# A change to a kernel

A Trainium2 kernel in raw Bass. Each change is traced through the code before it is run; then its result is given, and at the end why.

## The inputs

From the reference program:

~~~python
D_MODEL = 1024
BATCH = 1
SEQ = 1024
DEPTH = 1
DEC_BATCH = 1
DEC_SEQ = 64
PAST_LEN = 128
CHUNK = 64
D_CONV = D_MODEL
CONV_W = 31
D_GMLP = D_MODEL
GMLP_CHUNK = 128
GMLP_GROUPS = 8
GMLP_GW = D_GMLP // GMLP_GROUPS
N_HEADS = 8
HEAD_DIM = 128
N_KV = 2
GQA_G = N_HEADS // N_KV
IDX_HEADS = 8
IDX_DIM = 64
TOPK_MAX = 256
Q_BLOCK = 128
D_FF = 4 * D_MODEL
N_BRANCH = 3
EPS = 1e-6
IN_SPLIT = (2 * D_CONV, 2 * D_GMLP, N_HEADS * HEAD_DIM, N_KV * HEAD_DIM, N_KV * HEAD_DIM,
            IDX_HEADS * IDX_DIM, IDX_DIM, IDX_HEADS, N_BRANCH * D_MODEL)
IN_COLS = 2 * D_CONV + 2 * D_GMLP + N_HEADS * HEAD_DIM + 2 * N_KV * HEAD_DIM + IDX_HEADS * IDX_DIM + IDX_DIM + IDX_HEADS + N_BRANCH * D_MODEL
kernel_name = 'hybrid_stream_conv_gmlp_dsa_step'
_drawn_inputs = setup_inputs
def setup_inputs(seed: int = 0) -> dict:
    key = jax.random.key(seed)
    ks = iter(jax.random.split(key, 40))
    nrm = lambda shape, scale: scale * jax.random.normal(next(ks), shape, jnp.float32)
    D = D_MODEL
    return {
        'x_prompt': nrm((BATCH, SEQ, D), 1.0),
        'x_sample': nrm((DEC_BATCH, DEC_SEQ, D), 1.0),
        'c_prompt': nrm((BATCH, D), 1.0),
        'c_sample': nrm((DEC_BATCH, D), 1.0),
        'cache_k': nrm((DEPTH, DEC_BATCH, PAST_LEN, N_KV, HEAD_DIM), 1.0),
        'cache_v': nrm((DEPTH, DEC_BATCH, PAST_LEN, N_KV, HEAD_DIM), 1.0),
        'cache_kidx': nrm((DEPTH, DEC_BATCH, PAST_LEN, IDX_DIM), 1.0),
        'cache_conv': nrm((DEPTH, DEC_BATCH, CONV_W - 1, D_CONV), 0.5),
        'w_ada': nrm((DEPTH, D, 6 * D), 0.5 * D ** -0.5),
        'b_ada': nrm((DEPTH, 6 * D), 0.1),
        'g_norm1': 1.0 + nrm((DEPTH, D), 0.05),
        'w_in': nrm((DEPTH, D, IN_COLS), D ** -0.5),
        'w_dw': nrm((DEPTH, CONV_W, D_CONV), CONV_W ** -0.5),
        'b_dw': nrm((DEPTH, D_CONV), 0.02),
        'ln_c_g': 1.0 + nrm((DEPTH, D_CONV), 0.05),
        'ln_c_b': nrm((DEPTH, D_CONV), 0.02),
        'w_pa': nrm((DEPTH, D_CONV, D), D_CONV ** -0.5),
        'ln_v_g': 1.0 + nrm((DEPTH, D_GMLP), 0.05),
        'ln_v_b': nrm((DEPTH, D_GMLP), 0.02),
        'w_s': nrm((DEPTH, GMLP_GROUPS, GMLP_CHUNK, GMLP_CHUNK), GMLP_CHUNK ** -0.5),
        'b_s': 1.0 + nrm((DEPTH, GMLP_GROUPS, GMLP_CHUNK), 0.1),
        'w_pb': nrm((DEPTH, D_GMLP, D), D_GMLP ** -0.5),
        'g_q': 1.0 + nrm((DEPTH, HEAD_DIM), 0.05),
        'g_k': 1.0 + nrm((DEPTH, HEAD_DIM), 0.05),
        'w_pc': nrm((DEPTH, N_HEADS * HEAD_DIM, D), (N_HEADS * HEAD_DIM) ** -0.5),
        'w_o': nrm((DEPTH, D, D), D ** -0.5),
        'g_norm2': 1.0 + nrm((DEPTH, D), 0.05),
        'w_1': nrm((DEPTH, D, D_FF), D ** -0.5),
        'b_1': nrm((DEPTH, D_FF), 0.02),
        'w_2': nrm((DEPTH, D_FF, D), D_FF ** -0.5),
        'b_2': nrm((DEPTH, D), 0.02),
    }
def setup_inputs(seed=0):
    import zlib
    import numpy as np
    out = dict(_drawn_inputs(seed))
    spreads = {}
    factors = {'cache_k': 3.787,
     'cache_v': 2.789,
     'b_dw': 8.0,
     'ln_c_g': 8.0,
     'ln_c_b': 32.914,
     'ln_v_b': 2.909,
     'b_s': 4.396,
     'g_q': 8.0,
     'b_1': 6.128,
     'b_2': 47.329,
     'g_norm2': 3.456}
    for name, (base, spread) in spreads.items():
        noise = np.random.default_rng([zlib.crc32(name.encode()), seed]).standard_normal(out[name].shape)
        drawn = base * np.exp(spread * noise) if base else spread * noise
        out[name] = __import__('jax').numpy.asarray(drawn.astype(out[name].dtype))
    for name, factor in factors.items():
        out[name] = (out[name] * factor).astype(out[name].dtype)
    return out
~~~

## The kernel

This version passes the check below. Parts that the changes do not touch are left out, as marked.

~~~python
from contextlib import ExitStack
import concourse.bass as bass
from concourse import mybir
ALU = mybir.AluOpType
ACT = mybir.ActivationFunctionType
AX_X = mybir.AxisListType.X
F32 = mybir.dt.float32
F32R = mybir.dt.float32r
I32 = mybir.dt.int32
P = 128
D = 1024
KT = D // P
SEQ, DEC, PAST = 1024, 64, 128
TT = SEQ // P
CH = 3
CW = 364
NT = CH * CW
TOK = SEQ + DEC
# ... lines 19 to 23 left out
IH, IDIM = 8, 64
# ... lines 25 to 47 left out
N_U = N_GATE + 3 * KT
N_VG = N_U + KT
N_PC = N_VG + KT
# ... lines 51 to 56 left out
R_GN1, R_BDW, R_LCG, R_LCB, R_LVG, R_LVB, R_GN2, R_B2 = (KT * i for i in range(8))
# ... lines 58 to 60 left out
R_N = R_GK + 1
# ... lines 62 to 77 left out
def wait(eng, sem, value):
    if isinstance(value, int) and value <= 0:
        return
    eng.wait_ge(sem, value)
class Order:
    def __init__(self, eng, sem):
        self.eng, self.sem, self.n = eng, sem, 0
    def mark(self, ins):
        self.n += 1
        ins.then_inc(self.sem, 1)
    def settle(self):
        self.eng.wait_ge(self.sem, self.n)
def hybrid_stream_step(nc, x_prompt, x_sample, c_prompt, c_sample, cache_k, cache_v, cache_kidx, cache_conv,
# ... lines 91 to 93 left out
                       new_k_s, new_v_s, new_ki_s, new_conv_s, new_gv_s):
    with ExitStack() as ctx:
        def sem(name):
            return ctx.enter_context(nc.semaphore(name))
        base = 16640
        at = [base]
        def put(name, shape, dt=F32, offset=None):
            size = 4
            for s in shape[1:]:
                size *= s
            if offset is None:
                offset = at[0]
                at[0] += (size + 31) // 32 * 32
            return nc.alloc_sbuf_tensor_at(name, shape, dt, offset=offset)
        o_xa = at[0]
        xa = put("xa", [P, 2, KT, NT], F32R)
# ... lines 110 to 115 stand in the diff
        score = put("score", [P, SW])
        o_ap = at[0]
        apad = put("apad", [P, KT, APW])
        xT = put("xT", [P, KT, NT], offset=o_ap)
        qiT = put("qiT", [P, IH * IDIM // P, NT], offset=o_ap)
        kiT = put("kiT", [P, NKEY], offset=o_ap + 4 * (IH * IDIM // P) * NT)
        zT = put("zT", [P, KT, NT], offset=o_ap)
        probs1 = put("probs1", [P, G, SEQ], offset=o_ap)
        kT = put("kT", [P, NKV, NKEY])
        vtok = put("vtok", [P, TT + 2, NKV * DH])
        at[0] = max(at[0], o_b + 8 * KT * NT)
# ... lines 127 to 129 left out
        st = put("st", [P, 5, (TT + 1) * P])
        ident = put("ident", [P, P])
        mean_d = put("mean_d", [P, P])
        mean_h = put("mean_h", [P, P])
        o_dist = at[0]
        dist = put("dist", [P, SEQ])
        dist01 = put("dist01", [P, 3 * P])
        wmT = put("wmT", [P, KT, P])
# ... lines 138 to 142 left out
        par = put("par", [P, R_N])
# ... lines 144 to 154 left out
        one = put("one", [P, 1])
# ... lines 156 to 168 left out
        acc = ctx.enter_context(nc.psum_tensor("acc", [P, 2, CH, 512], F32))
        aux = ctx.enter_context(nc.psum_tensor("aux", [P, 2, 512], F32))
        xT_d = nc.dram_tensor("xT_d", [P, KT, NT], F32).ap()
        gate_d = nc.dram_tensor("gate_d", [3 * KT, P, NT], F32).ap()
        u_d = nc.dram_tensor("u_d", [KT, P, NT], F32).ap()
        q_d = nc.dram_tensor("q_d", [H, P, NT], F32).ap()
        ya_d = nc.dram_tensor("ya_d", [KT, P, NT], F32).ap()
        yb_d = nc.dram_tensor("yb_d", [KT, P, NT], F32).ap()
        m_d = nc.dram_tensor("m_d", [KT, P, NT], F32).ap()
        w_load = [sem("w_load0"), sem("w_load1")]
        w_hi, w_split = sem("w_hi"), sem("w_split")
        prod = sem("prod")
        ev_act = sem("ev_act")
        ev_dve = sem("ev_dve")
        o_dve, o_pool = sem("o_dve"), sem("o_pool")
        par_ld, par_tr, par_ok = sem("par_ld"), sem("par_tr"), sem("par_ok")
        ones_ok, iota_ok, dist_ok = sem("ones_ok"), sem("iota_ok"), sem("dist_ok")
        x_ld = [sem(f"x_ld{i}") for i in range(3)]
        x_tr, x_eva, x_evd, xs_d = sem("x_tr"), sem("x_eva"), sem("x_evd"), sem("xs_d")
# ... lines 188 to 194 stand in the diff
        kw_tr, kw_ev, ki_ok = sem("kw_tr"), sem("kw_ev"), sem("ki_ok")
        kc_ld, kc_tr, kc_ev = sem("kc_ld"), sem("kc_tr"), sem("kc_ev")
        cv_ld = sem("cv_ld")
        ws_ld, ws_tr, ws_eva, ws_evd, ws_ok = (sem(n) for n in ("ws_ld", "ws_tr", "ws_eva", "ws_evd", "ws_ok"))
# ... lines 199 to 207 left out
        kv_tr, kv_ev, k_out, q_st, out_dma = sem("kv_tr"), sem("kv_ev"), sem("k_out"), sem("q_st"), sem("out_dma")
        ln_sq, ln_mm, ln_mean, ln_var, ln_rt, ln_ok = (sem(n) for n in (
            "ln_sq", "ln_mm", "ln_mean", "ln_var", "ln_rt", "ln_ok"))
        lnc_c, lnc_n, lnc_s = sem("lnc_c"), sem("lnc_n"), sem("lnc_s")
# ... lines 212 to 218 stand in the diff
        pt_tr, pt_eva, pt_evd, pv_mm = sem("pt_tr"), sem("pt_eva"), sem("pt_evd"), sem("pv_mm")
        o_hi, o_lo = sem("o_hi"), sem("o_lo")
        g_ld, br_ld, m_st = ([sem(f"{n}{j}") for j in range(2)] for n in ("g_ld", "br_ld", "m_st"))
        br_hi, br_lo, mp_ld, m_ok, m_hi, m_lo = (sem(n) for n in ("br_hi", "br_lo", "mp_ld", "m_ok", "m_hi", "m_lo"))
# ... lines 223 to 231 left out
        def stage(i, n=NT, p=P):
            return st[0:p, i, 0:n]
        def chunks(ap):
            return ap.rearrange("p (c n) -> p c n", c=CH)
        def product(s, m=P):
            return acc[0:m, s, :, 0:CW]
# ... lines 238 to 245 left out
        def dist_of(t):
            first = SEQ - P - P * (1 if t == TT else t)
# ... lines 248 to 355 left out
        def _(pool):
            own = Order(pool, o_pool)
            own.mark(nc.gpsimd.memset(ident[:, :], 0.0))
            nc.gpsimd.memset(mean_d[:, :], 1.0 / D).then_inc(ones_ok, 1)
# ... lines 360 to 363 left out
            nc.gpsimd.memset(xT[:, :, TOK:NT], 0.0).then_inc(ones_ok, 1)
# ... lines 365 to 367 left out
            def split_tile(n, count, s, m=P, k=KT):
                pool.wait_ge(w_load[s], 16 * count)
                wait(pool, prod, n - 1)
                part = raw[:, s, 0:k, 0:m]
                nc.gpsimd.tensor_tensor(whi[:, s, 0:k, 0:m], part, one[:, 0:1].unsqueeze(2).broadcast_to([P, k, m]),
                                        ALU.mult).then_inc(w_hi, 1)
                pool.wait_ge(w_hi, n + 1)
                nc.gpsimd.tensor_tensor(wlo[:, s, 0:k, 0:m], part, whi[:, s, 0:k, 0:m].bitcast(F32),
                                        ALU.subtract).then_inc(w_split, 1)
# ... lines 377 to 380 left out
            def lo_parts(x, first):
                for k in range(KT):
                    pool.wait_ge(h_hi, first + k + 1)
                    nc.gpsimd.tensor_tensor(x[:, 1, k, :], stage(1 + 3 * (k % 2)), x[:, 0, k, :].bitcast(F32),
                                            ALU.subtract).then_inc(h_lo, 1)
# ... lines 386 to 389 left out
            nc.gpsimd.affine_select(out=wmT[:, :, :], in_=wmT[:, :, :], compare_op=ALU.is_ge, fill=0.0,
                                    base=0, pattern=[[0, KT], [1, P]], channel_multiplier=-1).then_inc(ws_ok, 1)
            with pool.Fori(0, (N_GLU - 1) // 2) as i:
# ... lines 393 to 396 left out
            with pool.Fori(0, KT) as i:
                for j in range(2):
                    split_pair(N_GLU + 2, i, j)
                pool.wait_ge(ev_act, 2 * i + (N_GLU + 2))
                nc.gpsimd.tensor_tensor(apad[:, bass.ds(i, 1), HIST:HIST + SEQ], st[:, 2:3, 0:SEQ],
                                        st[:, 3:4, 0:SEQ], ALU.mult)
                nc.gpsimd.tensor_tensor(apad[:, bass.ds(i, 1), APW - DEC:APW], st[:, 2:3, SEQ:TOK],
                                        st[:, 3:4, SEQ:TOK], ALU.mult).then_inc(glu_done, 1)
            with pool.Fori(0, (N_VG - N_GATE) // 2) as i:
                for j in range(2):
                    split_pair(N_GATE + 2, i, j)
# ... lines 408 to 415 stand in the diff
                pool.wait_ge(rs_ok, i + 1)
                part = probs(a, h)
                nc.gpsimd.tensor_scalar(part, part, ri[0:part.shape[0], i % H:i % H + 1], None, ALU.mult).then_inc(pr_ok, 1)
            for b, (n0, x) in enumerate(((N_PC + 2, xb), (N_PB + 2, xa))):
                with pool.Fori(0, KT // 2) as i:
                    for j in range(2):
                        pool.wait_ge(br_hi, 2 * i + (KT * b + j + 1))
                        nc.gpsimd.tensor_tensor(x[:, 1, bass.ds(2 * i + j, 1), :], st[:, 2 + j:3 + j, 0:NT],
                                                x[:, 0, bass.ds(2 * i + j, 1), :].bitcast(F32),
                                                ALU.subtract).then_inc(br_lo, 1)
                        split_pair(n0, i, j)
            with pool.Fori(0, KT // 2) as i:
                for j in range(2):
                    pool.wait_ge(m_hi, 2 * i + (j + 1))
                    nc.gpsimd.tensor_tensor(xb[:, 1, bass.ds(2 * i + j, 1), :], st[:, 4:5, 0:NT],
                                            xb[:, 0, bass.ds(2 * i + j, 1), :].bitcast(F32),
                                            ALU.subtract).then_inc(m_lo, 1)
# ... lines 433 to 435 left out
            with pool.Fori(0, KT // 2) as i:
                for j in range(2):
                    pool.wait_ge(sq_ok, 2 * i + (KT + j + 1))
                    pool.wait_ge(sq_add, 2 * i + (j + 1))
                    nc.gpsimd.tensor_tensor(stage(2), stage(2), stage(j), ALU.add).then_inc(sq_add, 1)
                    split_pair(N_WO + 2, i, j)
            lo_parts(xb, KT)
            def hidden_lo(m, j):
                pool.wait_ge(f_hi, m + 1)
                nc.gpsimd.tensor_tensor(xf[:, 1, j, :], stage(2 + j % 2), xf[:, 0, j, :].bitcast(F32),
                                        ALU.subtract).then_inc(f_lo, 1)
# ... lines 447 to 465 left out
        def _(act):
# ... lines 467 to 469 left out
            for t in range(TT + 1):
                act.wait_ge(x_tr, 2 * t + 1)
                r = rows(t)
                nc.scalar.activation(xT[:, 0:4, P * t:P * t + r],
                                     aux[:, 0, 0:4 * r].rearrange("p (k n) -> p k n", k=4), ACT.Copy).then_inc(x_eva, 1)
            def rms_and_hi(src, x, first):
                for k in range(KT):
                    wait(act, sq_mm, first + max(k - 1, 0))
                    nc.scalar.activation(stage(k % 2), src[:, k, :], ACT.Square).then_inc(sq_ok, 1)
                act.wait_ge(sq_mm, first + KT)
                root_and_hi(x, first)
            def root_and_hi(x, first):
                nc.scalar.activation(chunks(stage(2)), product(1), ACT.Sqrt, bias=eps[:, 0:1]).then_inc(rt_ok, 1)
                for k in range(KT):
                    act.wait_ge(h_ok, first + k + 1)
                    nc.scalar.activation(x[:, 0, k, :], stage(1 + 3 * (k % 2)), ACT.Copy).then_inc(h_hi, 1)
# ... lines 486 to 507 left out
            def qk_tile(n, s, idx):
                act.wait_ge(prod, n + 1)
                wait(act, qk_ok, idx)
                nc.scalar.activation(chunks(stage(0)), product(s), ACT.Copy)
                nc.scalar.activation(chunks(stage(1)), product(s), ACT.Square).then_inc(ev_act, 1)
                for c in range(CH):
                    act.wait_ge(qk_mm, CH * idx + (c + 1))
                    nc.scalar.activation(st[:, 2, CW * c:CW * (c + 1)], aux[:, c % 2, 0:CW], ACT.Sqrt,
                                         bias=eps[:, 0:1]).then_inc(qk_rt, 1)
            for j in range(NKV):
                qk_tile(N_KV + j, (N_KV + j) % 2, j)
                act.wait_ge(kv_ev, CH * (j + 1))
                act.dma_start(new_k_p[0, 0, :, j, :].rearrange("(t p) d -> p t d", p=P),
                              st[:, 4, 0:SEQ].rearrange("p (t d) -> p t d", t=TT)).then_inc(k_out, 16)
                act.dma_start(new_k_s[0, 0, :, j, :], st[0:DEC, 4, SEQ:SEQ + DH]).then_inc(k_out, 16)
            for j in range(NKV):
                n = N_KV + NKV + j
                act.wait_ge(prod, n + 1)
                act.wait_ge(qk_ok, NKV)
                wait(act, kv_tr, CH * (NKV + j) if j else 0)
                nc.scalar.activation(chunks(stage(0)), product(n % 2), ACT.Copy).then_inc(ev_act, 1)
            act.wait_ge(kv_ev, CH * 2 * NKV)
            act.dma_start(new_v_p[0, 0].rearrange("(t p) n d -> p t (n d)", p=P), vtok[:, 0:TT, :]).then_inc(out_dma, 16)
            act.dma_start(new_v_s[0, 0].rearrange("j n d -> j (n d)"), vtok[0:DEC, TT + 1, :]).then_inc(out_dma, 16)
# ... lines 532 to 540 left out
            for i, (t, c, w, h) in enumerate(SCORES):
                act.wait_ge(sc_mm, i + 1)
                wait(act, sc_add, i - 1)
# ... lines 544 to 546 left out
            with act.Fori(0, KT) as i:
                act.wait_ge(prod, 2 * i + (N_GLU + 1))
                act.wait_ge(glu_done, i + 1)
                nc.scalar.activation(chunks(stage(2)), product(N_GLU % 2), ACT.Copy).then_inc(ev_act, 1)
                act.wait_ge(prod, 2 * i + (N_GLU + 2))
                nc.scalar.activation(chunks(stage(3)), product((N_GLU + 1) % 2), ACT.Sigmoid).then_inc(ev_act, 1)
            act.wait_ge(sc_add, NSC)
            def gate_pair(i):
                for j in range(2):
                    act.wait_ge(prod, 2 * i + (N_GATE + 1 + j))
                    wait(act, gate_st[j], 16 * i)
                    nc.scalar.activation(chunks(stage(j)), product((N_GATE + j) % 2), ACT.Sigmoid).then_inc(ev_act, 1)
                    act.wait_ge(ev_act, 2 * i + (N_GATE + 1 + j))
# ... lines 560 to 562 left out
            with act.Fori(1, 3 * KT // 2) as i:
                gate_pair(i)
            with act.Fori(0, KT // 2) as i:
                for j in range(2):
                    act.wait_ge(prod, 2 * i + (N_U + 1 + j))
                    act.wait_ge(gate_st[j], 16 * i + 16 * 3 * KT // 2)
                    nc.scalar.activation(chunks(stage(j)), product((N_U + j) % 2), ACT.Gelu_apprx_tanh).then_inc(ev_act, 1)
                    act.wait_ge(ev_act, 2 * i + (N_U + 1 + j))
                    act.dma_start(u_d[bass.ds(2 * i + j, 1)].rearrange("a p n -> p (a n)"), stage(j)).then_inc(gate_st[j], 16)
            for j in range(2):
                act.wait_ge(gate_st[j], 16 * 4 * KT // 2)
            act.wait_ge(ada_mm, ADA1 + MODS - MOD1)
            act.dma_start(bs_row[:, :, :], b_s[0:1]).then_inc(bs_ld, 16)
            def layer_norm_stats(src, nth):
                first = KT * nth
# ... lines 578 to 584 stand in the diff
                act.wait_ge(ln_var, nth + 1)
                nc.scalar.activation(stage(4), stage(3), ACT.Sqrt, bias=eps[:, 0:1]).then_inc(ln_rt, 1)
            act.wait_ge(conv_ok, KT)
            act.wait_ge(tail_ev, 4)
            act.dma_start(new_conv_p[0, 0], st[0:HIST, 4, 0:D]).then_inc(tl_st, 16)
            act.dma_start(new_conv_s[0, 0], st[0:HIST, 3, 0:D]).then_inc(tl_st, 16)
            layer_norm_stats(apad, 0)
            act.wait_ge(iota_ok, 1)
            nc.scalar.activation(dist[:, :], dist[:, :], ACT.Abs).then_inc(dist_ok, 1)
            def swish_pair(i):
                for j in range(2):
                    act.wait_ge(lnc_n, 2 * i + (j + 1))
                    nc.scalar.activation(stage(j), stage(j), ACT.Silu, bias=par[:, bass.ds(2 * i + (R_LCB + j), 1)],
                                         scale=par[:, bass.ds(2 * i + (R_LCG + j), 1)]).then_inc(lnc_s, 1)
                    act.wait_ge(lnc_s, 2 * i + (j + 1))
# ... lines 600 to 633 stand in the diff
                    act.wait_ge(lg_mm, H * (t - 1))
                act.dma_start((qt, qt2)[t % 2][:, :, 0:rows(t)],
                              q_d[:, :, P * t:P * t + rows(t)].rearrange("h p n -> p h n")).then_inc(q_ld[t % 2], 16)
            load_q(0)
            load_q(1)
            def attended(a):
# ... lines 640 to 642 left out
                nc.scalar.activation(xa[:, 0, G * n:G * n + G, P * t:P * t + r],
                                     acc[:, n, 2, 0:G * r].rearrange("p (h q) -> p h q", h=G), ACT.Copy).then_inc(o_hi, 1)
            for nxt, h, a, blocks in attention_steps():
                for b in blocks:
                    i = FIRST[a] + b
                    if i % 2 == 0:
# ... lines 649 to 651 left out
                        wait(act, pv_mm, i - 1)
                        nc.scalar.activation(st[0:kr, 4, 0:G * r], aux[0:kr, 0, 0:G * r], ACT.Copy).then_inc(pt_eva, 1)
                if h == 0 and a >= 1:
                    attended(a - 1)
                if nxt is not None:
                    i = G * nxt + h
                    act.wait_ge(lg_mx, i + 1)
                    part = probs(nxt, h)
# ... lines 660 to 666 left out
            def branch_pair(b, i):
                for j in range(2):
# ... lines 669 to 672 left out
                    if b == 2:
                        wait(act, m_ok, idx - (KT + 1))
                    act.dma_start(stage(j), gate_d[bass.ds(2 * i + (gate + j), 1)].rearrange("a p n -> p (a n)"))\
                       .then_inc(g_ld[j], 16)
                    if b:
                        wait(act, m_ok, idx - KT)
                        if b == 2:
                            wait(act, m_lo, 2 * i + j)
                        act.dma_start(stage(4), m_d[bass.ds(2 * i + j, 1)].rearrange("a p n -> p (a n)")).then_inc(mp_ld, 16)
                    if b < 2:
                        wait(act, br_lo, idx - 1)
# ... lines 684 to 686 left out
                        nc.scalar.activation((xb, xa)[b][:, 0, bass.ds(2 * i + j, 1), :], st[:, 2 + j:3 + j, 0:NT],
                                             ACT.Copy).then_inc(br_hi, 1)
                        act.wait_ge(m_ok if b else ev_dve, idx + 1 - (KT if b else 0))
                        act.dma_start(m_d[bass.ds(2 * i + j, 1)].rearrange("a p n -> p (a n)"), stage(j)).then_inc(m_st[j], 16)
                    else:
                        act.wait_ge(m_ok, idx + (1 - KT))
                        nc.scalar.activation(xb[:, 0, bass.ds(2 * i + j, 1), :], st[:, 4:5, 0:NT], ACT.Copy).then_inc(m_hi, 1)
            act.wait_ge(o_lo, len(ATT))
            for b in range(3):
                if b == 1:
                    act.wait_ge(prod, N_PB)
                if b == 2:
                    act.wait_ge(prod, N_PA)
# ... lines 700 to 740 left out
        def _(dve):
            own = Order(dve, o_dve)
# ... lines 743 to 806 left out
            def norm_qk(idx, out_pieces, gain):
# ... lines 808 to 810 left out
                for out, a, b in out_pieces:
                    ins = nc.vector.scalar_tensor_tensor(out, st[:, 0, a:b], gain, st[:, 3, a:b], ALU.mult, ALU.mult)
# ... lines 813 to 836 left out
            for i, (t, c, w, h) in enumerate(SCORES):
                dve.wait_ge(sc_relu, i + 1)
                out = score_of(t)[:, c:c + w]
                part = st[0:rows(t), i % 2, 0:w]
# ... lines 841 to 887 left out
            with dve.Fori(0, KT) as i:
                row = apad[:, bass.ds(i, 1), :].rearrange("p a n -> p (a n)")
# ... lines 890 to 897 left out
                for a, b in halves:
                    nc.vector.tensor_scalar(conv[:, a:b], row[:, 1 + a:1 + b], tap[:, 1:2], par[:, bass.ds(i + R_BDW, 1)],
                                            ALU.mult, ALU.add).then_inc(conv_ch, 1)
                for m, w in enumerate(list(range(2, CONV_W)) + [0]):
                    for c, (a, b) in enumerate(halves):
                        dve.wait_ge(conv_ch, 2 * CONV_W * i + (2 * m + c + 1))
                        nc.vector.scalar_tensor_tensor(conv[:, a:b], row[:, w + a:w + b], tap[:, w:w + 1], conv[:, a:b],
                                                       ALU.mult, ALU.add).then_inc(conv_ch, 1)
# ... lines 906 to 908 left out
                nc.vector.tensor_copy(row[:, SEQ:TOK], conv[:, CONV_N - DEC:CONV_N]).then_inc(conv_ok, 1)
# ... lines 910 to 914 left out
            def layer_norm_stats(nth):
                dve.wait_ge(ln_mean, nth + 1)
                step(nc.vector.tensor_tensor(stage(3), stage(2), stage(2), ALU.mult))
                step(nc.vector.scalar_tensor_tensor(chunks(stage(3)), product(1), 1.0, chunks(stage(3)),
                                                    ALU.mult, ALU.subtract))
                nc.vector.tensor_scalar(stage(3), stage(3), 0.0, None, ALU.max).then_inc(ln_var, 1)
                dve.wait_ge(ln_rt, nth + 1)
                nc.vector.reciprocal(stage(3), stage(4)).then_inc(ln_ok, 1)
                dve.wait_ge(ln_ok, nth + 1)
# ... lines 924 to 929 left out
            def centre_pair(i):
                for j in range(2):
                    wait(dve, ya_st[j], 16 * i)
                    nc.vector.tensor_tensor(st[:, j:j + 1, 0:NT], apad[:, bass.ds(2 * i + j, 1), 0:NT], st[:, 2:3, 0:NT],
                                            ALU.subtract).then_inc(lnc_c, 1)
                    dve.wait_ge(lnc_c, 2 * i + (j + 1))
                    nc.vector.tensor_tensor(stage(j), stage(j), stage(3), ALU.mult).then_inc(lnc_n, 1)
# ... lines 937 to 939 left out
            dve.wait_ge(lnc_n, KT)
            dve.wait_ge(dist_ok, 1)
            for u, t in enumerate(STILES):
                r, w = rows(t), WIDTH[t]
                sc, bar = score_of(t), s_cand[0:r, u:u + 1].bitcast(F32)
                tie, rank, more = st[0:r, 2, 0:w], st[0:r, 3, 0:w], s_cnt[0:r, u:u + 1]
                own.mark(nc.vector.tensor_scalar(tie, sc, bar, None, ALU.is_equal))
                step(nc.vector.tensor_scalar(rank, sc, bar, 0.0, ALU.is_gt, ALU.add, accum_out=more))
                own.mark(nc.vector.tensor_scalar(more, more, -1.0, float(TOPK_S if t == TT else TOPK), ALU.mult, ALU.add))
                step(nc.vector.tensor_tensor_scan(rank, tie, tie, 0.0, ALU.add, ALU.max))
                step(nc.vector.scalar_tensor_tensor(tie, rank, more, tie, ALU.is_le, ALU.mult))
                step(nc.vector.scalar_tensor_tensor(tie, sc, bar, tie, ALU.is_gt, ALU.add))
                step(nc.vector.tensor_scalar(tie, tie, 0.5, BIG, ALU.is_lt, ALU.mult))
                step(nc.vector.tensor_tensor(sc, tie, dist_of(t), ALU.add))
            for t in range(2):
                own.mark(nc.vector.tensor_copy(dist01[:, t * P:t * P + WIDTH[t]], dist_of(t)))
            own.settle()
            for t in range(2):
                own.mark(nc.vector.memset(dist01[0:CHUNK, t * P + WIDTH[t] - CHUNK:t * P + WIDTH[t]], BIG))
# ... lines 959 to 992 stand in the diff
                dve.wait_ge(pr_exp, i + 1)
                nc.vector.reciprocal(ri[0:r, i % H:i % H + 1], rs[0:r, i % H:i % H + 1]).then_inc(rs_ok, 1)
            def attended(a):
                t, n = ATT[a]
                r = rows(t)
                dve.wait_ge(o_hi, a + 1)
                cols = xa[:, :, G * n:G * n + G, P * t:P * t + r]
                nc.vector.tensor_tensor(cols[:, 1], acc[:, n, 2, 0:G * r].rearrange("p (h q) -> p h q", h=G),
                                        cols[:, 0].bitcast(F32), ALU.subtract).then_inc(o_lo, 1)
            for nxt, h, a, blocks in attention_steps():
                if nxt is not None:
                    i = G * nxt + h
                    t, n = ATT[nxt]
                    part = probs(nxt, h)
# ... lines 1007 to 1010 left out
                    nc.vector.scalar_tensor_tensor(part, bias_of(t), -float(2.0 ** (-8.0 * (i % H + 1) / H)),
                                                   acc[0:r, h % 2, :, :].rearrange("p c n -> p (c n)")[:, 0:w],
                                                   ALU.mult, ALU.add).then_inc(lg_ev, 1)
# ... lines 1014 to 1019 left out
                for b in blocks:
                    j = FIRST[a] + b
                    if j % 2:
# ... lines 1023 to 1025 left out
                        wait(dve, pv_mm, j - 1)
# ... lines 1027 to 1033 left out
            for b in range(3):
                def gated_pair(i):
                    for j in range(2):
                        n = (N_PC, N_PB, N_PA)[b]
                        dve.wait_ge(prod, 2 * i + (n + j + 1))
                        dve.wait_ge(g_ld[j], 16 * (i + (KT // 2 * b + 1)))
                        ins = nc.vector.tensor_tensor(chunks(stage(j)), product((n + j) % 2), chunks(stage(j)), ALU.mult)
# ... lines 1041 to 1045 left out
                        nc.vector.tensor_tensor(stage(j) if b == 1 else stage(4), stage(j), stage(4), ALU.add).then_inc(m_ok, 1)
# ... lines 1047 to 1049 left out
            with dve.Fori(0, KT // 2) as i:
                for j in range(2):
                    dve.wait_ge(prod, 2 * i + (N_WO + j + 1))
                    for part, c0, c1, g in pieces((N_WO + j) % 2):
                        row = x1T[:, bass.ds(2 * i + j, 1), c0:c1].rearrange("p a (c n) -> p (a c) n", n=part.shape[2])
                        ins = nc.vector.scalar_tensor_tensor(row, part, mod[:, g, bass.ds(2 * i + (M_G1 + j), 1)], row,
# ... lines 1056 to 1065 left out
            def hidden_group(g, last):
                for j in range(1, FG + 1 - last):
                    square(FG * g + j, j % FG)
                for j in range(KT):
                    n = N_GRP + FG - last + j
                    dve.wait_ge(prod, GT * g + (n + 1))
                    for part, c0, c1, grp in pieces(n % 2):
                        row = flat(x1T[:, j, c0:c1], part.shape[2])
                        ins = nc.vector.scalar_tensor_tensor(row, part, mod[:, grp, M_G2 + j:M_G2 + j + 1], row,
# ... lines 1075 to 1086 left out
        def _(pe):
# ... lines 1088 to 1200 left out
            def to_tokens(src, first, done):
                for m, (tiles, bank) in enumerate(((range(0, 4), 0), (range(4, 8), 1), ((TT,), 0))):
                    if m == 2:
                        pe.wait_ge(done, first + 1)
                    for q, t in enumerate(tiles):
                        part = src(t)
                        last = nc.tensor.transpose(aux[0:part.shape[1], bank, P * q:P * (q + 1)], part, ident[:, :])
                    yield last
            pe.wait_ge(kc_ev, 1)
            pe.wait_ge(ws_eva, 1)
            for j in range(NKV):
                pe.wait_ge(ev_act, N_KV + j - 1)
                gemm(N_KV + j, (N_KV + j) % 2, xa)
                if j:
                    pe.wait_ge(kv_ev, CH * j)
# ... lines 1216 to 1220 left out
            for j in range(NKV):
                n = N_KV + NKV + j
                pe.wait_ge(ev_act, n - 1)
                gemm(n, n % 2, xa)
                pe.wait_ge(ev_act, n + 1)
                pe.wait_ge(kv_ev, CH * (NKV + j))
                for last in to_tokens(lambda t: st[:, 0, P * t:P * t + rows(t)], CH * (NKV + j), kv_ev):
                    last.then_inc(kv_tr, 1)
            pe.wait_ge(kv_ev, CH * 2 * NKV)
            with pe.Fori(0, H // 2) as i:
                for j in range(2):
                    pe.wait_ge(ev_act, 2 * i + (N_Q + j - 1))
                    gemm(2 * i + (N_Q + j), (N_Q + j) % 2, xa)
                    head_means(2 * i + (NKV + j))
            pe.wait_ge(ev_act, N_GLU)
            pe.wait_ge(ki_ok, 1)
            pe.wait_ge(qk_rt, CH * (NKV + H))
            for i, (t, c, w, h) in enumerate(SCORES):
                wait(pe, sc_relu, i - 1)
                half = IDIM * (h % 2)
                nc.tensor.matmul(aux[0:rows(t), i % 2, 0:w], qiT[half:half + IDIM, h // 2, P * t:P * t + rows(t)],
                                 kiT[half:half + IDIM, kcol(t) + c:kcol(t) + c + w], start=True, stop=True).then_inc(sc_mm, 1)
# ... lines 1243 to 1250 left out
            with pe.Fori(0, (N_VG - N_GATE) // 2) as i:
                for j in range(2):
                    pe.wait_ge(ev_act, 2 * i + (N_GATE + j - 1))
                    gemm(2 * i + (N_GATE + j), (N_GATE + j) % 2, xa)
                    modulate(i, j)
            def layer_norm_sums(src, nth):
                for k in range(KT):
                    for c in range(CH):
                        nc.tensor.matmul(acc[:, 0, c, 0:CW], mean_d[:, :], src[:, k, CW * c:CW * (c + 1)],
                                         start=(k == 0), stop=(k == KT - 1))
                    pe.wait_ge(ln_sq, KT * nth + k + 1)
                    for c in range(CH):
                        last = nc.tensor.matmul(acc[:, 1, c, 0:CW], mean_d[:, :], st[:, k % 2, CW * c:CW * (c + 1)],
                                                start=(k == 0), stop=(k == KT - 1))
                    last.then_inc(ln_mm, 1)
            pe.wait_ge(conv_ok, KT)
            pe.wait_ge(ev_act, N_VG)
            pe.wait_ge(mod_ok, 4)
            for m in range(4):
                if m >= 2:
                    pe.wait_ge(tail_ev, m - 1)
                for k in range(4):
                    last = nc.tensor.transpose(aux[0:HIST, m % 2, P * k:P * (k + 1)], ctail[:, 4 * (m % 2) + k, m // 2, :],
                                               ident[:, :])
# ... lines 1275 to 1308 stand in the diff
                t, n = ATT[a]
                r, w, i = rows(t), WIDTH[t], G * a + h
                if i % H == 0:
                    pe.wait_ge(q_ld[t % 2], 16 * (t // 2 + 1))
                wait(pe, lg_ev, i - 1)
                for c in range(0, w, 512):
                    last = nc.tensor.matmul(acc[0:r, h % 2, c // 512, 0:min(512, w - c)], (qt, qt2)[t % 2][:, i % H, 0:r],
                                            kT[:, n, kcol(t) + c:kcol(t) + min(c + 512, w)], start=True, stop=True)
                last.then_inc(lg_mm, 1)
            def transposes(a, b):
# ... lines 1319 to 1321 left out
                wait(pe, (pt_eva, pt_evd)[i % 2], i // 2)
                for h in range(G):
                    if b == 0:
                        pe.wait_ge(pr_ok, G * a + h + 1)
                    last = nc.tensor.transpose(aux[0:kr, i % 2, r * h:r * (h + 1)], probs(a, h)[:, col:col + kr],
                                               ident[0:r, 0:r])
                last.then_inc(pt_tr, 1)
            def values(a, b):
# ... lines 1330 to 1334 left out
                if b == 0:
                    wait(pe, o_lo, a - 1)
                nc.tensor.matmul(acc[:, n, 2, 0:G * r], vtok[0:kr, kt, DH * n:DH * (n + 1)],
                                 st[0:kr, 4, 512 * (i % 2):512 * (i % 2) + G * r],
                                 start=(b == 0), stop=(b == len(kts) - 1)).then_inc(pv_mm, 1)
            for nxt, h, a, blocks in attention_steps():
                if nxt is not None:
                    logits(nxt, h)
                for b in blocks:
                    transposes(a, b)
                    if b:
                        values(a, b - 1)
                if a >= 0 and h == G - 1:
                    values(a, FIRST[a + 1] - FIRST[a] - 1)
            pe.wait_ge(o_lo, len(ATT))
            gemm_pairs(N_PC, KT, xa, ev_dve, 0)
            gemm_pairs(N_PB, KT, xb, ev_dve, KT, br_lo, 0)
            gemm_pairs(N_PA, KT, xa, ev_dve, 2 * KT, br_lo, KT)
            gemm_pairs(N_WO, KT, xb, ev_dve, 3 * KT, m_lo, 0)
            pe.wait_ge(sq_add, KT + 1)
            for c in range(CH):
                last = nc.tensor.matmul(acc[:, 1, c, 0:CW], mean_d[:, :], st[:, 2, CW * c:CW * (c + 1)],
# ... lines 1357 to 1360 left out
            def hidden_group(g, first, last):
                n = N_GRP
                for j in range(1, FG + 1 - last):
                    if j <= 2 and not (first and j == 2):
                        if not first:
                            pe.wait_ge(ev_dve, KT * g + (4 * KT + j - 2))
                    else:
                        pe.wait_ge(ev_act, FG * g + (N_PC + j - 1))
                    gemm(GT * g + n, n % 2, xb)
                    n += 1
                for j in range(KT):
                    if j < 2:
                        pe.wait_ge(ev_act, FG * g + (N_PC + FG - last + j))
# ... lines 1374 to 1384 left out
            for t in range(TT + 1):
                r = rows(t)
                for half, done in ((0, y_eva), (1, y_evd)):
                    wait(pe, done, t)
# ... lines 1389 to 1414 left out
~~~

## The check

Each version is built for the chip and then run in the instruction-level simulator with its race detector on. The run must end, and the outputs must be finite and agree with the reference within bounds. A version can fail by a data race, a semaphore race, a deadlock, NaN or inf, wrong values, a read of memory that it has not written, or a refusal by the build. The simulator fills memory that was never written with NaN and refuses most reads of bytes that still belong to an earlier tile.

## Change 1, to the kernel above

~~~diff
--- before.py
+++ after.py
@@ -110,6 +110,8 @@
         x1T = put("x1T", [P, KT, NT], offset=o_xa)
         xf = put("xf", [P, 2, FG, NT], F32R, offset=o_xa + 4 * KT * NT)
         wada = put("wada", [P, ADA1, KT, 2 * P], offset=o_xa)
+        vgc, vgt, mixed = (put(n, [P, 2, (TT + 1) * P], offset=o_xa + 8 * m * (TT + 1) * P)
+                           for m, n in enumerate(("vgc", "vgt", "mixed")))
         o_b = at[0]
         xb = put("xb", [P, 2, KT, NT], F32R)
         at[0] = o_b
@@ -188,7 +190,7 @@
         silu_ok, ada_mm, mod_ok = sem("silu_ok"), sem("ada_mm"), sem("mod_ok")
         ada_ld = [sem(f"ada_ld{s}") for s in range(ADA1)]
         wmod_ld = [sem("wmod_ld0"), sem("wmod_ld1")]
-        u_ld = sem("u_ld")
+        u_ld = [sem("u_ld0"), sem("u_ld1")]
         sq_ok, sq_mm, rt_ok = sem("sq_ok"), sem("sq_mm"), sem("rt_ok")
         sq_add = sem("sq_add")
         h_ok, h_hi, h_lo = sem("h_ok"), sem("h_hi"), sem("h_lo")
@@ -212,7 +214,9 @@
         ya_st = [sem("ya_st0"), sem("ya_st1")]
         tail_tr, tail_ev, tl_st = sem("tail_tr"), sem("tail_ev"), sem("tl_st")
         vg_ch, vg_ok, vg_tr, vg_ev = sem("vg_ch"), sem("vg_ok"), sem("vg_tr"), sem("vg_ev")
-        mix_mm, mix_ev, yb_ok, yb_st, gv_st = (sem(n) for n in ("mix_mm", "mix_ev", "yb_ok", "yb_st", "gv_st"))
+        mix_mm, mix_ev, yb_ok, yb_st = (sem(n) for n in ("mix_mm", "mix_ev", "yb_ok", "yb_st"))
+        gv_st = [sem("gv_st0"), sem("gv_st1")]
+        v_add = sem("v_add")
         q_ld = [sem("q_ld0"), sem("q_ld1")]
         lg_mm, lg_ev, lg_mx = sem("lg_mm"), sem("lg_ev"), sem("lg_mx")
         pr_exp, rs_ok, pr_ok = sem("pr_exp"), sem("rs_ok"), sem("pr_ok")
@@ -408,8 +412,18 @@
             pool.wait_ge(ada_mm, ADA1 + MODS - MOD1)
             nc.gpsimd.iota(dist[:, :], pattern=[[-1, SEQ]], base=SEQ - P, channel_multiplier=1,
                            allow_small_or_imprecise_dtypes=True).then_inc(iota_ok, 1)
+            pool.wait_ge(ya_st[0], 16 * KT // 2)
+            pool.wait_ge(ln_ok, 1)
+            for s in (0, 4):
+                nc.gpsimd.memset(stage(s), 0.0).then_inc(v_add, 1)
             with pool.Fori(0, KT // 2) as i:
                 for j in range(2):
+                    for m in range(2):
+                        pool.wait_ge(ln_sq, 2 * i + (KT + j + 1))
+                        pool.wait_ge(v_add, 4 * i + (2 * j + m + 1))
+                        total = st[:, 4 * m:4 * m + 1, 0:NT]
+                        part = zT[:, bass.ds(2 * i + j, 1), :] if m == 0 else st[:, 1:2, 0:NT]
+                        nc.gpsimd.tensor_tensor(total, total, part, ALU.add).then_inc(v_add, 1)
                     split_pair(N_VG + 2, i, j)
             for i in range(len(ATT) * G):
                 a, h = divmod(i, G)
@@ -578,7 +592,9 @@
                 for k in range(KT):
                     wait(act, ln_mm, first + max(k - 1, 0))
                     nc.scalar.activation(stage(k % 2), src[:, k, 0:NT], ACT.Square).then_inc(ln_sq, 1)
-                act.wait_ge(ln_mm, first + KT)
+                mean_and_root(nth)
+            def mean_and_root(nth):
+                act.wait_ge(ln_mm, KT + nth)
                 if nth == 1:
                     act.wait_ge(mask_ok, 1)
                 nc.scalar.activation(chunks(stage(2)), product(0), ACT.Copy).then_inc(ln_mean, 1)
@@ -600,34 +616,51 @@
                     act.dma_start(ya_d[bass.ds(2 * i + j, 1)].rearrange("a p n -> p (a n)"), stage(j)).then_inc(ya_st[j], 16)
             with act.Fori(0, KT // 2) as i:
                 swish_pair(i)
+            act.wait_ge(ya_st[1], 16 * KT // 2)
             with act.Fori(0, KT // 2) as i:
                 for j in range(2):
                     act.wait_ge(prod, 2 * i + (N_VG + j + 1))
                     nc.scalar.activation(zT[:, bass.ds(2 * i + j, 1), :].rearrange("p a (c n) -> p (a c) n", c=CH),
                                          product((N_VG + j) % 2), ACT.Gelu_apprx_tanh).then_inc(ev_act, 1)
-            act.wait_ge(ev_act, N_PC)
-            act.wait_ge(ya_st[0], 16 * KT // 2)
-            act.wait_ge(ya_st[1], 16 * KT // 2)
-            layer_norm_stats(zT, 1)
-            with act.Fori(0, KT // 2) as i:
-                for j in range(2):
-                    act.wait_ge(vg_ok, 2 * i + (j + 1))
-                    act.dma_start(zT[:, bass.ds(2 * i + j, 1), :].rearrange("p a n -> p (a n)"),
-                                  u_d[bass.ds(2 * i + j, 1)].rearrange("a p n -> p (a n)")).then_inc(u_ld, 16)
-                    act.wait_ge(vg_ev, 6 * i + (3 * j + 3))
-                    act.dma_start(new_gv_s[0, 0, :, bass.ds(2 * P * i + P * j, P)],
-                                  st[0:DEC, 1, SEQ:SEQ + P]).then_inc(gv_st, 16)
+                    act.wait_ge(ev_act, 2 * i + (N_VG + j + 1))
+                    act.wait_ge(v_add, 4 * i + (2 * j + 2))
+                    nc.scalar.activation(st[:, 1:2, 0:NT], zT[:, bass.ds(2 * i + j, 1), :], ACT.Square).then_inc(ln_sq, 1)
+            mean_and_root(1)
+            def load_u(i, j):
+                act.wait_ge(vg_ok, 2 * i + (j + 1))
+                act.dma_start(zT[:, bass.ds(2 * i + j, 1), :].rearrange("p a n -> p (a n)"),
+                              u_d[bass.ds(2 * i + j, 1)].rearrange("a p n -> p (a n)")).then_inc(u_ld[j % 2], 16)
+            def store_gv(i, j):
+                act.wait_ge(vg_ev, 6 * i + (3 * j + 3))
+                act.dma_start(new_gv_s[0, 0, :, bass.ds(2 * P * i + P * j, P)],
+                              vgt[0:DEC, j % 2, SEQ:SEQ + P]).then_inc(gv_st[j % 2], 16)
+            def store_yb(i, j):
+                wait(act, yb_ok, 2 * i + (j + 1))
+                act.dma_start(yb_d[bass.ds(2 * i + j, 1)].rearrange("a p n -> p (a n)"),
+                              zT[:, bass.ds(2 * i + j, 1), :].rearrange("p a n -> p (a n)")).then_inc(yb_st, 16)
+            def mix_pair(i, first=False, last=False):
+                for j in range(2):
+                    if not (last and j):
+                        load_u(i, j + 1)
+                        store_gv(i, j + 1)
                     for m, (a, b) in enumerate(((0, 512), (512, SEQ), (SEQ, TOK))):
                         act.wait_ge(mix_mm, 6 * i + (3 * j + m + 1))
                         if m == 0:
-                            act.wait_ge(yb_ok, 2 * i + (j + 1))
-                        nc.scalar.activation(st[:, 4, a:b], aux[:, (m + 1) % 2, 0:b - a], ACT.Copy).then_inc(mix_ev, 1)
-                    act.wait_ge(yb_ok, 2 * i + (j + 2))
-                    act.dma_start(yb_d[bass.ds(2 * i + j, 1)].rearrange("a p n -> p (a n)"),
-                                  zT[:, bass.ds(2 * i + j, 1), :].rearrange("p a n -> p (a n)")).then_inc(yb_st, 16)
+                            wait(act, yb_ok, 2 * i + (j - 1))
+                        nc.scalar.activation(mixed[:, j, a:b], acc[:, j, m, 0:b - a], ACT.Copy).then_inc(mix_ev, 1)
+                    if not (first and j == 0):
+                        store_yb(i, j - 1)
+            load_u(0, 0)
+            store_gv(0, 0)
+            mix_pair(0, first=True)
+            with act.Fori(1, KT // 2 - 1) as i:
+                mix_pair(i)
+            mix_pair(KT // 2 - 1, last=True)
+            store_yb(KT // 2 - 1, 1)
             act.wait_ge(q_st, 16 * H)
             act.wait_ge(out_dma, 16 * 4)
-            act.wait_ge(gv_st, 16 * KT)
+            for j in range(2):
+                act.wait_ge(gv_st[j], 16 * KT // 2)
             act.wait_ge(yb_st, 16 * KT)
             def load_q(t):
                 if t >= 2:
@@ -959,34 +992,46 @@
             own.settle()
             dve.sem_inc(mask_ok, 1)
             layer_norm_stats(1)
-            own.mark(nc.vector.memset(st[:, 4, TOK:NT], 0.0))
-            own.mark(nc.vector.memset(st[:, 0, NT:(TT + 1) * P], 0.0))
+            for j in range(2):
+                own.mark(nc.vector.memset(mixed[:, j, TOK:NT], 0.0))
+                own.mark(nc.vector.memset(vgc[:, j, NT:(TT + 1) * P], 0.0))
             own.settle()
-            dve.wait_ge(ln_ok, 2)
-            dve.sem_inc(yb_ok, 1)
-            def mix_pair(i):
+            def normalised(i, j):
+                row = zT[:, bass.ds(2 * i + j, 1), :].rearrange("p a n -> p (a n)")
+                out = vgc[:, j % 2, 0:NT]
+                wait(dve, vg_tr, 6 * i + 3 * (j - 1))
+                nc.vector.tensor_tensor(out, row, stage(2), ALU.subtract).then_inc(vg_ch, 1)
+                dve.wait_ge(vg_ch, 4 * i + (2 * j + 1))
+                nc.vector.tensor_tensor(out, out, stage(3), ALU.mult).then_inc(vg_ch, 1)
+                dve.wait_ge(vg_ch, 4 * i + (2 * j + 2))
+                nc.vector.tensor_scalar(out, out, par[:, bass.ds(2 * i + (R_LVG + j), 1)],
+                                        par[:, bass.ds(2 * i + (R_LVB + j), 1)], ALU.mult, ALU.add).then_inc(vg_ok, 1)
+            def by_token(i, j):
+                wait(dve, gv_st[j % 2], 16 * (i + j // 2))
+                wait(dve, mix_mm, 6 * i + 3 * (j - 1))
+                for m, (a, w) in enumerate(((0, 512), (512, 512), (SEQ, P))):
+                    dve.wait_ge(vg_tr, 6 * i + (3 * j + m + 1))
+                    src = aux[:, m, 0:w] if m < 2 else acc[:, j % 2, 2, P:2 * P]
+                    nc.vector.tensor_copy(vgt[:, j % 2, a:a + w], src).then_inc(vg_ev, 1)
+            def mix_pair(i, last=False):
                 for j in range(2):
                     row = zT[:, bass.ds(2 * i + j, 1), :].rearrange("p a n -> p (a n)")
-                    wait(dve, vg_tr, 6 * i + 3 * j)
-                    nc.vector.tensor_tensor(stage(0), row, stage(2), ALU.subtract).then_inc(vg_ch, 1)
-                    dve.wait_ge(vg_ch, 4 * i + (2 * j + 1))
-                    nc.vector.tensor_tensor(stage(0), stage(0), stage(3), ALU.mult).then_inc(vg_ch, 1)
-                    dve.wait_ge(vg_ch, 4 * i + (2 * j + 2))
-                    nc.vector.tensor_scalar(stage(0), stage(0), par[:, bass.ds(2 * i + (R_LVG + j), 1)],
-                                            par[:, bass.ds(2 * i + (R_LVB + j), 1)], ALU.mult, ALU.add).then_inc(vg_ok, 1)
-                    wait(dve, gv_st, 16 * (2 * i + j))
-                    wait(dve, mix_mm, 6 * i + 3 * j)
-                    for m, (a, w, r) in enumerate(((0, 512, P), (512, 512, P), (SEQ, P, P))):
-                        dve.wait_ge(vg_tr, 6 * i + (3 * j + m + 1))
-                        nc.vector.tensor_copy(st[0:r, 1, a:a + w], aux[0:r, m % 2, 0:w]).then_inc(vg_ev, 1)
+                    if not last:
+                        normalised(i, j + 2)
+                    if not (last and j):
+                        by_token(i, j + 1)
                     dve.wait_ge(mix_ev, 6 * i + (3 * j + 3))
-                    dve.wait_ge(u_ld, 16 * (2 * i + (j + 1)))
-                    nc.vector.tensor_tensor(row, row, stage(4), ALU.mult).then_inc(yb_ok, 1)
+                    dve.wait_ge(u_ld[j], 16 * (i + 1))
+                    nc.vector.tensor_tensor(row, row, mixed[:, j, 0:NT], ALU.mult).then_inc(yb_ok, 1)
+            normalised(0, 0)
+            normalised(0, 1)
+            by_token(0, 0)
             mix_pair(0)
-            with dve.Fori(1, KT // 2) as i:
+            with dve.Fori(1, KT // 2 - 1) as i:
                 mix_pair(i)
-            dve.wait_ge(gv_st, 16 * KT)
-            own.settle()
+            mix_pair(KT // 2 - 1, last=True)
+            for j in range(2):
+                dve.wait_ge(gv_st[j], 16 * KT // 2)
             dve.wait_ge(yb_st, 16 * KT)
             def one_over_sum(i):
                 r = rows(i // H)
@@ -1275,34 +1320,45 @@
                 last.then_inc(tail_tr, 1)
             layer_norm_sums(apad, 0)
             pe.wait_ge(ln_ok, 1)
-            pe.wait_ge(lnc_n, KT)
             gemm_pairs(N_VG, KT, xa, ev_act, N_VG)
             pe.wait_ge(ev_act, N_PC)
-            layer_norm_sums(zT, 1)
+            pe.wait_ge(v_add, 2 * KT + 2)
+            for m in range(2):
+                for c in range(CH):
+                    last = nc.tensor.matmul(acc[:, m, c, 0:CW], mean_d[:, :], st[:, 4 * m, CW * c:CW * (c + 1)],
+                                            start=True, stop=True)
+            last.then_inc(ln_mm, 1)
             pe.wait_ge(ln_ok, 2)
             pe.wait_ge(tail_ev, 4)
             pe.wait_ge(bs_ld, 16)
             pe.wait_ge(ws_ok, 1)
-            def mix_pair(i):
-                for j in range(2):
-                    pe.wait_ge(vg_ok, 2 * i + (j + 1))
-                    wait(pe, mix_ev, 6 * i + 3 * j)
-                    for last in to_tokens(lambda t: st[:, 0, P * t:P * (t + 1)], 6 * i + 3 * j, vg_ev):
-                        last.then_inc(vg_tr, 1)
+            def transposed(i, j):
+                pe.wait_ge(vg_ok, 2 * i + (j + 1))
+                wait(pe, vg_ev, 6 * i + 3 * j)
+                for m, tiles in enumerate((range(0, 4), range(4, 8), (TT,))):
+                    for q, t in enumerate(tiles):
+                        out = aux[:, m, P * q:P * (q + 1)] if m < 2 else acc[:, j % 2, 2, P:2 * P]
+                        last = nc.tensor.transpose(out, vgc[:, j % 2, P * t:P * (t + 1)], ident[:, :])
+                    last.then_inc(vg_tr, 1)
+            def mix_pair(i, last_pair=False):
+                for j in range(2):
+                    if not (last_pair and j):
+                        transposed(i, j + 1)
                     g = bass.ds(2 * i + j, 1)
+                    pe.wait_ge(vg_ev, 6 * i + (3 * j + 3))
+                    wait(pe, mix_ev, 6 * i + 3 * (j - 1))
                     for m, tiles in enumerate((range(0, 4), range(4, 8), (TT,))):
-                        bank = (m + 1) % 2
-                        pe.wait_ge(vg_ev, 6 * i + (3 * j + min(m + 2, 3)))
-                        if m == 2:
-                            pe.wait_ge(mix_ev, 6 * i + (3 * j + 1))
                         for q, t in enumerate(tiles):
                             r = rows(t)
-                            out = aux[:, bank, P * q:P * q + r]
-                            nc.tensor.matmul(out, st[:, 1, P * t:P * (t + 1)], wmT[:, g, 0:r], start=True, stop=False)
+                            out = acc[:, j, m, P * q:P * q + r]
+                            nc.tensor.matmul(out, vgt[:, j, P * t:P * (t + 1)], wmT[:, g, 0:r], start=True, stop=False)
                             last = nc.tensor.matmul(out, ones_row[:, :], bs_row[:, g, 0:r], start=False, stop=True)
                         last.then_inc(mix_mm, 1)
-            with pe.Fori(0, KT // 2) as i:
+            transposed(0, 0)
+            mix_pair(0)
+            with pe.Fori(1, KT // 2 - 1) as i:
                 mix_pair(i)
+            mix_pair(KT // 2 - 1, last_pair=True)
             pe.wait_ge(ev_act, N_PC)
             pe.wait_ge(mix_ev, CH * KT)
             def logits(a, h):
~~~

### Trace

1. The hunks, in order.
- New tensors vgc, vgt, mixed, each [P, 2, 1152], laid over xa.
- u_ld and gv_st become pairs; v_add is new.
- Pool: zeroes stage(0) and stage(4), adds zT rows and stage(1) into them, counted on v_add.
- Act: mean_and_root split off; Square of each zT row into stage(1) inside the Gelu loop; load_u, store_gv, store_yb, and mix_pair copying acc[:, j, m] to mixed.
- DVE: normalised, by_token, mix_pair on vgc, vgt, mixed, aux and acc[:, j%2, 2].
- PE: drops `pe.wait_ge(lnc_n, KT)`; six matmuls replace layer_norm_sums(zT, 1); transposed and mix_pair on aux and acc.

2. Space. Each new tensor is 2·1152·4 = 9216 bytes, at offsets 0, 9216, 18432, ending at 27648. xa holds 2·8·1092·4 = 69888. They fit and `at[0]` is untouched. Last reader of xa is the N_VG gemm. DVE first writes vgc after layer_norm_stats(1), behind ln_mean 2, behind `ln_mm` 9, issued by PE after those gemms. Ordered.

3. The removed `pe.wait_ge(lnc_n, KT)`. Can the Gelu write zT, which aliases apad, while centre_pair still reads apad? Act runs swish_pair first, with `act.wait_ge(lnc_n, 2 * i + (j + 1))` reaching 8 on the last trip. The Gelu loop follows on that queue, so the wait survives on Act. PE's gemm into acc is behind `ln_ok` 1, which covers both reads of product(0) and product(1).

4. Pool memsets. stage(0) is last read by the ya store: `pool.wait_ge(ya_st[0], 64)`. stage(4) was read by the new_conv_p store (tl_st), then rewritten by the Sqrt and read by the reciprocal; `ln_ok` 1 covers the latter, and the handling of tl_st lies in lines left out. The printed mask code uses stages 2 and 3 only, so Pool's totals are not disturbed.

5. v_add counts. With k = 2i+j, memsets give 1 and 2; the adds give 2k+3 (m=0) and 2k+4 (m=1). Add (k, m) waits 2k+m+1: (0,0) waits 1, the stage(0) memset; (0,1) waits 2, the stage(4) memset; (1,0) waits 3, add (0,0); (7,1) waits 16, add (6,1). Each waits for the previous write to the same total. Act's Square k waits 2k+2: k=0 needs both memsets, k=1 needs 4, add (0,1), the last reader of stage(1). `ln_sq` stands at 8 after the first norm, so KT+k+1 is Square k, itself behind `ev_act` for Gelu k. stage(1)'s store is covered by `act.wait_ge(ya_st[1], 64)`. Final value 18 equals `2 * KT + 2`.

6. Cycle through split_pair? Pool add k waits Square k, which waits gemm N_VG+k. split_pair(N_VG + 2, i, j) prepares tile N_VG+2+k after add k, so gemm k needs only the split of trip k-2. Act's wait 2k+2 needs add (k-1,1), which precedes. The chain moves forward.

7. Statistics. mean_d times the summed rows equals the sum over k of the old accumulation. `ln_mm` is 8 after the first norm, 9 after the new group; `KT + nth` gives 8 and 9. The first norm's result is unchanged. Sqrt overwrites stage(4) after ln_var 2, after the matmuls read it.

8. Mix counters, tile k. vg_tr, vg_ev, mix_mm, mix_ev rise by 3 per tile; vg_ok and yb_ok by 1; vg_ch by 2. normalised(k) waits vg_tr 3(k-1), which means transposes of tile k-2, same vgc slot. Its vg_ch waits 2k+1, 2k+2 match the order 0,1,2,… by_token(k) waits gv_st[k%2] at 16·(k//2): for k=2, 16; for k=7 (i=3, j=1) 48, the store of tile 5. It also waits mix_mm 3(k-1), the readers of the vgt slot. With the seed increment of yb_ok removed, yb_ok = k+1 after tile k; Act's wait k-1 is tile k-2's read of mixed[:, j], and store_yb(i, j-1) waits k for tile k-1. u_ld[j] at 16(i+1): the next load on that semaphore, tile k+2, is issued in Act's trip k+1 and waits vg_ok k+3, raised by normalised(k+2), which DVE issues at the start of trip k.

9. Can load k+2 be in flight while DVE still waits u_ld for tile k? Act issues load_u(k+2) at the start of trip k+1, after trip k's copies. DVE's `dve.wait_ge(u_ld[j], 16 * (i + 1))` is preceded only by `mix_ev` 3k+3. Act's trip k ends with store_yb(k-1), waiting yb_ok k, tile k-1 only. Nothing makes load k+2 wait for load k to finish or for yb_ok k+1. For k=0: load 0 issued, load 2 issued once vg_ok is 3; u_ld[0] ≥ 16 can be met by a mix of both. The Trainium skill's page "DMA: Bandwidth & Descriptors" states that two DMAs in flight on one semaphore can fill the count early. This is a semaphore race, unless an earlier fault stops the run. gv_st is safe: store k+2 waits vg_ev, behind DVE's wait on store k.

10. PSUM banks. acc[:, s, 2] is one bank. It now holds the transpose of tile k (columns 128:256, s = k%2), read by DVE, and mix output m=2 (columns 0:64), read by Act. Transposed(k) waits vg_ok k+1 and vg_ev 3k. Does it wait for Act's read of tile k-2 in that bank? Take k=2. PE order: transposed(0), transposed(1), matmuls 0, transposed(2), matmuls 1. Transposed(2) waits vg_ok 3, raised by normalised(2), whose only wait on another engine is vg_tr 3; and vg_ev 6, raised by by_token(1), whose waits are gv_st[1] 0, mix_mm 0, vg_tr 6. DVE's wait on mix_ev 3 comes after by_token(1). PE's `mix_ev` wait before matmuls 0 is −3, skipped, and before matmuls 1 is 0. So the transpose writes acc[:, 0, 2, 128:256] directly after matmuls 0, while Act copies acc[:, 0, 2, 0:64] once mix_mm reaches 3, after its two 512-wide copies. The old `wait(pe, mix_ev, 6 * i + 3 * j)` was dropped. The Trainium skill's page "PSUM — Partial Sum Buffer" says two engines on one bank and quadrant collide even at different addresses. All 128 partitions are used by both. Unordered.

11. Same bank, DVE against Act. by_token(2) reads acc[:, 0, 2] in DVE's trip 1, after mix_ev 3 in trip 0, so it follows Act's read. Matmuls k follow by_token(k) through vg_ev 3k+3. aux banks: transposed(k) waits vg_ev 3k, all copies of tile k-1. Those close. Operands are legal: Pool touches SBUF only, DVE takes one PSUM input, each matmul stays in a bank. Padding: vgc columns 1092:1152 and mixed 1088:1092 are memset before use.

12. Weighing. Two unordered pairs exist on every schedule. The bank conflict on acc[:, 0, 2] arises at Act's third copy of tile 0 against transposed(2). Load 2 is issued only after that copy, in Act's trip 1, so the u_ld race comes later. If the detector compared bytes only, the disjoint columns would pass and the u_ld race would follow. The forecast is a PSUM bank data race first.

Verdict before the run: it fails with a data race (chance of passing: 12 in 100).

### Result

The version failed with a data race.

~~~text
PsumBankConflict: PSUM bank conflict (core 0): Activation READ(acc) and the earlier PE WRITE(acc) both use PSUM bank 2, partitions 0-31, and nothing orders them: the earlier instruction is PE instruction #6043 and engine Activation is only synchronized with PE instructions through #6034.
Prior Instruction I-8185 :  PE Matmult out=[dt.float32@acc_set+1152:[[3072, 128], [1, 128]]] in=[dt.float32@ident_70_set:[[128, 128], [1, 128]], dt.float32@vgc_53_set+1024:[[2304, 128], [1, 128]]] start_tensor_calc=True stop_tensor_calc=True is_transpose=True tile_size=(128, 128) tile_position=(0, 0)  update:S[vg_tr]++1
Current Instruction I-2249 : ACT Activation wait:S[mix_mm]>=3 out=[dt.float32@mixed_55_set+1024:[[2304, 128], [1, 64]]] in=[dt.float32@acc_set+1024:[[3072, 128], [1, 64]], 0, 1, 0] func=ActivationFunctionType.Copy  update:S[mix_ev]++1
~~~

## Trying a fix

Step 10: PE #6043 is tile 2's last transpose into acc bank 2; Activation's tile-0 copy, waiting `mix_mm` 3, knows PE only through #6034. `transposed` needs the `mix_ev` wait itself. Step 9's `u_ld` race also needs mending: each load must follow its semaphore's previous load.

~~~diff
--- before.py
+++ after.py
@@ -628,4 +628,5 @@
             mean_and_root(1)
             def load_u(i, j):
+                wait(act, u_ld[j % 2], 16 * (i + j // 2))
                 act.wait_ge(vg_ok, 2 * i + (j + 1))
                 act.dma_start(zT[:, bass.ds(2 * i + j, 1), :].rearrange("p a n -> p (a n)"),
@@ -1334,4 +1335,5 @@
             pe.wait_ge(ws_ok, 1)
             def transposed(i, j):
+                wait(pe, mix_ev, 6 * i + 3 * (j - 1))
                 pe.wait_ge(vg_ok, 2 * i + (j + 1))
                 wait(pe, vg_ev, 6 * i + 3 * j)
~~~

For tile k, PE now waits `mix_ev` 3(k-1), the copies of tile k-2, whose matmuls PE issued earlier, so no cycle arises. Load k waits 16·(k//2), all earlier loads on its semaphore: load 2 waits 16, load 7 waits 48, so no later increment can fill DVE's count. The counts match the existing `gv_st` waits. Remaining risk: a hidden conflict at the aliases of xa or stage slots in left-out lines. Chance of passing: 85 in 100.

The patched version read memory that it had not written, or went out of bounds.

~~~text
RuntimeError: Attempt to read data for sbuf tensor xa_49 (id: 6) accessed memory that's potentially conflicting with
  - vgc_53 (line 107, 
~~~

### A second try, on top of the first

The PSUM bank conflict is gone; another fault that it hid now shows. The message, cut after `line 107`, reports a read of xa_49 over bytes of vgc_53. The three tensors cover elements 0 to 6911 of xa, so they also own columns 1088 to 1091 of rows 0 to 5 in half 0: row 0 starts its padding at 1088, row 5 at 6548. `attended` rewrites only token columns up to 1088 through Activation; half 1 starts at 8736. The N_PC gemm likely reads all 1092 columns and so meets those bytes. The placement line set this off. A repair can write the padding through xa once the overlays are dead. DVE's point after `yb_st` has waited for every user; moving the tensors would need layout lines left out.

~~~diff
--- before.py
+++ after.py
@@ -1035,4 +1035,8 @@
                 dve.wait_ge(gv_st[j], 16 * KT // 2)
             dve.wait_ge(yb_st, 16 * KT)
+            own.mark(nc.vector.tensor_scalar(xa[:, 0, :, TOK:NT],
+                                             par[:, 0:KT * (NT - TOK)].rearrange("p (k n) -> p k n", k=KT),
+                                             0.0, None, ALU.mult))
+            own.settle()
             def one_over_sum(i):
                 r = rows(i // H)
~~~

The write puts zeros in four columns of all eight rows of half 0, through an F32R output as the other DVE writes to xa. The source is 32 parameter columns, finite and already loaded. It precedes every `o_lo` increment, and PE waits for all of those before N_PC. The remaining risk is a second alias fault behind the cut message, or an access-pattern refusal by the build. Chance of passing: 82 in 100.

The patched version passed the check.

The run confirms the patched version on the simulator, though it was not run on a chip. The patch cures both faults; the `u_ld` wait was tested by no run alone. The `mix_ev` wait holds all nine transposes of a tile, while only the `m == 2` one writes `acc`, so it could stand before that one. The zero write also covers rows 6 and 7, outside the overlays. That N_PC's gemm reads the padding rests on left-out lines. A matmul keeps the columns of its moving operand apart, so those bytes could reach only columns `TOK:NT` of its products; whether any output depends on these also rests on left-out lines. The zero write is shown only to satisfy the check.

## Why change 1 failed

The Trainium skill's page "PSUM — Partial Sum Buffer" gives the rule: two engines on one PSUM bank and quadrant must be ordered, even at disjoint columns. Before the change these transposes used `aux` behind `wait(pe, mix_ev, 6 * i + 3 * j)`. A chip is exposed: by that page, an overlap raises `PSUM_COLLISION` and corrupts reads (not run).

The second fault breaks the check's own rule: most reads, this one included, may not meet bytes that still belong to another tensor laid there. Before the change no other tensor laid there was written between the N_VG and N_PC gemms, so the padding of xa still belonged to it.

For `u_ld`, an increment that a wait does not count must be ordered after the wait or after the increments that it counts. One semaphore per parity does not supply that order by itself.

The trace in hindsight. Step 10 decided it, with the right pair and counts. The first message settles step 12's doubt: the detector compares banks.

Step 10, "directly after matmuls 0": eight transposes into `aux` come first; the ninth is the one that writes `acc`.

Step 2, "Last reader of xa is the N_VG gemm": `gemm_pairs(N_PC, KT, xa, ev_dve, 0)` and the N_PA gemms read it later. What columns `TOK:NT` then hold went unchecked, and the second run failed there.

Step 9, "preceded only by `mix_ev` 3k+3": the waits in `normalised` and `by_token` also precede it; none orders load k+2, so the reasoning stands. No run showed this race by itself, since the first patch already closed it.

Step 4 rested on left-out `tl_st` handling, step 6 on the left-out `split_pair`.

To carry over. When pipelining moves a TensorE output into spare columns of a PSUM bank that another engine reads, list every engine's access to that bank and find the wait that orders each pair from two different engines in one quadrant, two reads included. Disjoint columns do not make such a wait unnecessary. When a tensor is laid over another, list the later readers of the old one too, and check that every byte they read that the new tensor has overwritten, padding included, is written again first.
